# A change to a kernel

A Trainium2 kernel in raw Bass. Each change is traced through the code before it is run; then its result is given, and at the end why.

## The inputs

From the reference program:

~~~python
D_MODEL = 1024
BATCH = 1
SEQ = 128
DEPTH = 2
DEC_BATCH = 1
DEC_SEQ = 256
PAST_LEN = 128
GRID_W = 64
EPS = 1e-6
SSD_HEADS = 16
SSD_HEAD_DIM = 64
D_INNER = SSD_HEADS * SSD_HEAD_DIM
SSD_GROUPS = 2
HEADS_PER_GROUP = SSD_HEADS // SSD_GROUPS
SSD_STATE = 128
SSD_CONV = 3
SSD_CHUNK = 128
CONV_CH = D_INNER + 2 * SSD_GROUPS * SSD_STATE
MLA_HEADS = 16
Q_LORA = 384
KV_LORA = 256
QK_NOPE = 64
ROPE_DIM = 32
V_DIM = 64
ROPE_THETA = 10000.0
Q_BLOCK = 128
ATTN_SCALE = (QK_NOPE + ROPE_DIM) ** -0.5
FFT_GROUPS = 4
FFT_GROUP_W = 256
FFT_W = FFT_GROUPS * FFT_GROUP_W
D_FF = 2816
FFN_CONV = 3
N_BRANCH = 3
OFF_XBC = D_INNER
OFF_DT = OFF_XBC + CONV_CH
OFF_QD = OFF_DT + 2 * SSD_HEADS
OFF_KVD = OFF_QD + Q_LORA
OFF_FFT = OFF_KVD + KV_LORA + ROPE_DIM
IN_COLS = OFF_FFT + FFT_W
kernel_name = "hybrid_ssd_mla_fnet_diffusion_step"
~~~

The reference program's inputs, by name, type and shape:

~~~text
x_prompt: float32 [1, 128, 1024]
x_sample: float32 [1, 256, 1024]
cache_ckv: float32 [1, 2, 128, 256]
cache_kpe: float32 [1, 2, 128, 32]
state_ssm: float32 [1, 2, 2, 16, 64, 128]
c: float32 [1, 1024]
c_ctx: float32 [1024]
w_ada: float32 [2, 1024, 6144]
b_ada: float32 [2, 6144]
g_pre_mix: float32 [2, 1024]
g_post_mix: float32 [2, 1024]
g_pre_ffn: float32 [2, 1024]
g_post_ffn: float32 [2, 1024]
w_in: float32 [2, 1024, 4288]
w_gate: float32 [2, 1024, 3072]
b_gate: float32 [2, 3072]
w_o: float32 [2, 1024, 1024]
conv_ssd_w: float32 [2, 3, 1536]
conv_ssd_b: float32 [2, 1536]
dt_bias: float32 [2, 2, 16]
a_log: float32 [2, 2, 16]
d_skip: float32 [2, 16]
g_ssd_norm: float32 [2, 1024]
w_ssd_out: float32 [2, 1024, 1024]
g_q_norm: float32 [2, 384]
w_q_up: float32 [2, 384, 1536]
g_kv_norm: float32 [2, 256]
w_kv_up: float32 [2, 256, 2048]
w_mla_out: float32 [2, 1024, 1024]
w_fft_out: float32 [2, 1024, 1024]
w_up: float32 [2, 1024, 5632]
conv_ffn_w: float32 [2, 3, 5632]
conv_ffn_b: float32 [2, 5632]
w_down: float32 [2, 2816, 1024]
~~~

## The kernel

This version passes the check below. Parts that the changes do not touch are left out, as marked.

~~~python
from contextlib import ExitStack
import numpy as np
import concourse.bass as bass
from concourse import mybir
F32 = mybir.dt.float32
F32R = mybir.dt.float32r
BF16 = mybir.dt.bfloat16
ALU = mybir.AluOpType
ACT = mybir.ActivationFunctionType
AX = mybir.AxisListType
P = 128
LAYERS = 2
CTX, LAT, PAST = 128, 256, 128
T = CTX + LAT
# ... lines 15 to 17 left out
HEADS = 16
HALF = HEADS // 2
HD = 64
STATE = 128
ROPE = 32
# ... lines 23 to 32 left out
CHUNKS = T // P
# ... lines 34 to 38 left out
for _name, _count in (("proj", 18), ("z", 8), ("out_ssd", 16), ("heads0", 8), ("heads1", 8),
                      ("out_mla", 16), ("f", 8), ("out_fft", 16), ("w_o", 8),
                      ("up0", 22), ("down0", 11), ("up1", 22), ("down1", 11)):
    STAGES[_name] = (TILES, _count)
    TILES += _count
TURNS = TILES // RING
assert TILES % RING == 0
SIDE = 12
SIDE_TILES = 4
SIDE_SLOT = [0, 1, 2, 3, 0, 1, 0, 1, 0, 1, 0, 1]
SIDE_QUEUE = [0, 1, 2, 3, 0, 1, 0, 1, 0, 1, 0, 1]
SIDE_ARRIVED = [16, 16, 16, 32, 48, 48, 64, 64, 80, 80, 96, 96]
PARAMS = {}
N_PARAMS = 0
for _name, _count in (("b_ada", 48), ("g_pre_mix", 8), ("g_post_mix", 8), ("g_pre_ffn", 8), ("g_post_ffn", 8),
                      ("b_gate", 24), ("conv_w", 36), ("conv_b", 12), ("ffn_w", 132), ("ffn_b", 44),
                      ("d_skip", 8), ("g_ssd", 8), ("g_q", 3), ("g_kv", 2), ("dt_bias", 32), ("a_log", 32)):
    PARAMS[_name] = (N_PARAMS, _count)
# ... lines 57 to 63 stand in the diff
N_KEPT = CONSTS["dft_ch"][0]
N_DFT = N_CONSTS - N_KEPT
class Signal:
    def __init__(self, sem, per_layer):
        self.sem, self.per_layer = sem, per_layer
    def at(self, layer, n):
# ... lines 70 to 76 stand in the diff
    with ctx:
        def sb(name, shape, dt=F32):
            return ctx.enter_context(nc.sbuf_tensor(name, shape, dt))
        def sem(name):
            return ctx.enter_context(nc.semaphore(name))
        def signal(name, per_layer):
            return Signal(sem(name), per_layer)
        consts = sb("consts", [P, N_KEPT])
        params = sb("params", [P, N_PARAMS])
        raw = sb("raw", [P, RING, 1024])
        w_hi = sb("w_hi", [P, AHEAD, 1024], F32R)
        w_lo = sb("w_lo", [P, AHEAD, 1024], F32R)
        x = sb("x", [P, DB, T])
        cond_pad = sb("cond_pad", [P, DB, 32])
        mod = sb("mod", [P, DB, 2])
        cond = mod
        coef = sb("coef", [P, 6, DB, 2])
        h_hi = sb("h_hi", [P, DB, T], F32R)
        h_lo = sb("h_lo", [P, DB, T], F32R)
        in_hi = sb("in_hi", [P, DB * T + KVB * KEYS + QB * T], F32R)
        in_lo = sb("in_lo", [P, DB * T + KVB * KEYS + QB * T], F32R)
        y_hi, y_lo = (v[:, 0:FF_H * T].rearrange("p (k n) -> p k n", k=FF_H) for v in (in_hi, in_lo))
        kvq_hi, kvq_lo = (v[:, DB * T:] for v in (in_hi, in_lo))
        wide = sb("wide", [P, DB, T])
        mix = sb("mix", [P, DB, T])
        rstd = sb("rstd", [P, T])
        conv = sb("conv", [P, AHEAD, T])
        gate = sb("gate", [P, T])
        root = gate
        gated = sb("gated", [P, T])
        kpe = sb("kpe", [96, KEYS])
        ckv = sb("ckv", [P, KVB, KEYS])
        stat = sb("stat", [P, 8])
        region = sb("region", [P, 12 * 1024])
        def view(at, shape):
            n = int(np.prod(shape))
            v = region[:, at:at + n]
# ... lines 114 to 127 left out
        b_tok = view(4608, [CHUNKS, 256])
        cb = view(5376, [CHUNKS * 2, P])
        kpe_raw = region[:, 6144:6144 + CTX]
        xdt = view(6912, [2, D])
        decay = view(8960, [2 * HALF, P])
        h_state = view(8960, [2, D])
        x_end = view(6912, [2, D])
        off_tok = view(6912, [2, D])
        xs_tok = mix[:, :, :].rearrange(tok_major).rearrange("p (c n) -> p c n", c=CHUNKS)
        wide_tok = wide[:, :, :].rearrange(tok_major).rearrange("p (c n) -> p c n", c=CHUNKS)
        ctx_states = wide_tok
        scaled = wide_tok[:, 2, :]
        q_t = view(0, [HALF, T])
        k_t = view(3072, [HALF, KEYS])
        v_tok = view(7168, [4, HALF, HD])
        prob_t = view(9216, [3, PROB])
        prob = [wide[:, :, :].rearrange(tok_major)[:, i * PROB:(i + 1) * PROB] for i in range(2)]
        rot = conv
# ... lines 146 to 153 stand in the diff
        def mod_rows(g):
            if g == 4:
                return region[:, 12032:12032 + 2 * P]
            return dts[:, :, :].rearrange("p a b -> p (a b)")[:, g % 2 * 2 * P:(g % 2 + 1) * 2 * P]
        top, bias, total, share = ([dts[:, 8, 12 * i + 3 * j:12 * i + 3 * j + 3] for i in range(2)] for j in range(4))
# ... lines 159 to 164 stand in the diff
            return consts[:, at:at + n] if at < N_KEPT else dft[:, at - N_KEPT:at - N_KEPT + n]
        def param(name, i=0, n=1):
            at = PARAMS[name][0]
            return params[:, at + i:at + i + n]
        ident = const("ident")
        ones = const("ones")
        tri = [const("tri")[:, 0:P], const("tri")[:, P:2 * P]]
        dft_ch = const("dft_ch").rearrange("p (k n) -> p k n", k=2)
        dft_lat = const("dft_lat").rearrange("p (k s n) -> p k s n", k=2, s=2)
        dft_ctx = const("dft_ctx").rearrange("p (s n) -> p s n", s=2)
        cos, sin = const("cos"), const("sin")
        pick = const("pick")
# ... lines 177 to 215 left out
        silu_done = signal("silu_done", XBC_B + FF_B + DB)
        ag_value = signal("ag_value", FF_B)
        misc_copied = signal("misc_copied", 1)
        cache_in = signal("cache_in", 32)
        params_in = signal("params_in", 16)
        caches_free = signal("caches_free", 1)
        kpe_ready = signal("kpe_ready", 3)
        kpe_spread = signal("kpe_spread", 1)
        ckv_ready = signal("ckv_ready", 1)
        transposed = signal("transposed", CHUNKS)
        tok_ready = signal("tok_ready", CHUNKS)
        dt_turned = signal("dt_turned", 1)
# ... lines 228 to 233 stand in the diff
        decay_ready = signal("decay_ready", 4 * CHUNKS)
        weighted = signal("weighted", 4 * CHUNKS)
        y_diag = signal("y_diag", 4 * CHUNKS)
        y_added = signal("y_added", 2 * CHUNKS)
        state_in = signal("state_in", 16)
        ends_ready = signal("ends_ready", 4)
        states_made = signal("states_made", 4)
        new_state = signal("new_state", 2)
        state_out = signal("state_out", 32)
        state_next = signal("state_next", 2)
        off_made = signal("off_made", 4)
        off_ready = signal("off_ready", 4)
# ... lines 246 to 271 left out
        ch_made = signal("ch_made", CHUNKS * GROUPS)
        ch_taken = signal("ch_taken", CHUNKS * GROUPS)
# ... lines 274 to 283 left out
        dve_chain = signal("dve_chain", DVE_LINKS)
# ... lines 285 to 312 left out
        def spread(ap, n):
            return ap.unsqueeze(2).broadcast_to([ap.shape[0], ap.shape[1], n])
        def repeat(ap, n):
            return ap.unsqueeze(1).broadcast_to([ap.shape[0], n, ap.shape[1]])
        def dt_turn(pe, L):
            pe.wait_ge(misc_copied.sem, misc_copied.at(L, 1))
            settle(pe, pe_marks)
            for c in range(CHUNKS):
                m = pe.transpose(ps[:, 6, c * 32:(c + 1) * 32], dt_t[:, c * P:(c + 1) * P], ident[0:32, 0:32])
            m.then_inc(dt_turned.sem, 1)
        def cumulate(pe, L):
            pe.wait_ge(dt_ready.sem, dt_ready.at(L, 1))
            dta = dts[:, 1, :].rearrange("p (c d h) -> p c d h", c=CHUNKS, d=2)
# ... lines 326 to 331 stand in the diff
            def turn_tokens(n):
                c, at = TOKEN_ORDER[n]
                at *= 512
                cols = slice(c * P, (c + 1) * P)
                for b in range(10):
                    m = pe.transpose(flat[:, at + b * P:at + (b + 1) * P], xbc[:, b, cols], ident)
                m.then_inc(transposed.sem, 1)
            late_tile(0)
            pe.wait_ge(silu_done.sem, silu_done.at(L, 10))
            pe.wait_ge(rows_out.sem, rows_out.at(L, 5))
            pe.wait_ge(taken.sem, taken.at(L, STAGES["proj"][0] + 12 + AHEAD))
            turn_tokens(0)
            late_tile(1)
# ... lines 345 to 351 left out
            def state(n):
                d, c = STATES[n]
                pe.wait_ge(ends_ready.sem, ends_ready.at(L, n + 1))
                pe.wait_ge(tok_ready.sem, tok_ready.at(L, 2 if n == 0 else CHUNKS))
# ... lines 356 to 372 left out
            def chunk_products():
                pe.wait_ge(tok_ready.sem, tok_ready.at(L, CHUNKS))
                pe.wait_ge(silu_done.sem, silu_done.at(L, XBC_B))
                for c in range(CHUNKS):
# ... lines 377 to 384 left out
            late_tile(4)
            state(2)
            state(3)
            entering(0)
            pe.wait_ge(taken.sem, taken.at(L, STAGES["proj"][0] + 18 + AHEAD))
            for n in range(1, 4):
                entering(n)
            def rows(u):
                c, g, d = UNITS[u]
                if u >= 2:
                    pe.wait_ge(decay_ready.sem, decay_ready.at(L, u - 1))
                for h in range(HALF):
# ... lines 397 to 409 stand in the diff
                for b in range(DB):
                    m = pe.transpose(ps[:, 2 * c + b // 4, b % 4 * P:(b % 4 + 1) * P], off_tok[:, c, b * P:(b + 1) * P],
                                     ident)
                m.then_inc(off_turned.sem, 1)
            for u, (c, g, d) in enumerate(UNITS):
                if u + 1 < len(UNITS):
                    rows(u + 1)
                if u == 0:
                    pe.wait_ge(off_back.sem, off_back.at(L, 2))
                if d == 0 and u >= 8:
                    pe.wait_ge(y_added.sem, y_added.at(L, u // 2 - 3))
                pe.wait_ge(xdt_ready.sem, xdt_ready.at(L, u + 1))
                pe.wait_ge(weighted.sem, weighted.at(L, u + 1))
                for h in range(HALF):
                    half = h % 2 * HD
                    m = pe.matmul(ps[half:half + HD, (u // 2) % 4, h // 2 * P:(h // 2 + 1) * P],
                                  xdt[:, d, (g * HALF + h) * HD:(g * HALF + h + 1) * HD], decay[:, u % 2 * HALF + h, :],
                                  start=(d == 0 and h < 2), stop=(d == 1), skip_group_check=True)
                m.then_inc(y_diag.sem, 1)
        def head_bank(half, t):
            return 2 * ((t - STAGES[f"heads{half}"][0]) % 4)
        def head_tile(pe, L, half, i, product, weights, tile_in):
            t = STAGES[f"heads{half}"][0] + i
# ... lines 433 to 436 left out
            if half and i == 2:
                pe.wait_ge(p_out.sem, p_out.at(L, HALF))
            if half and i == 3:
                pe.wait_ge(y_lo_made.sem, y_lo_made.at(L, DB + HALF // 2))
# ... lines 441 to 444 left out
            elif i < 6:
# ... lines 446 to 448 left out
            else:
                for s in range(KEYS // P):
                    cols = slice(s * P, (s + 1) * P)
                    parts = []
                    for kk in range(KVB):
                        wh, wl = weights(t, 0, n=256, at=kk * 256)
                        parts.append((ckv_hi[:, kk, cols], ckv_lo[:, kk, cols], wh, wl))
                    m = product(ps[:, b + s // 2, (s % 2) * 256:(s % 2 + 1) * 256], parts)
            m.then_inc(used.sem, 1)
        def attention(pe, L, half, tile, done, fill):
            t0 = STAGES[f"heads{half}"][0]
# ... lines 460 to 468 left out
            base = half * HALF
            def scores(h):
                if h >= 2:
                    pe.wait_ge(exped.sem, exped.at(L, base + h - 1))
                for qt in range(CHUNKS):
# ... lines 474 to 478 left out
            def turn(h):
# ... lines 480 to 483 left out
                pe.transpose(flat[:, 2048:2048 + P], p[:, 0:P], ident)
                for qt in range(2):
                    for j in range(3):
                        at = 2048 + CTX + j * LAT + qt * P
                        m = pe.transpose(flat[:, at:at + P], p[:, CTX + qt * T + j * P:CTX + qt * T + (j + 1) * P], ident)
# ... lines 489 to 505 left out
            for h in range(HALF):
                if h + 2 < HALF:
# ... lines 508 to 511 left out
                if h == HALF - 2:
                    pe.wait_ge(exped.sem, exped.at(L, base + HALF - 1))
# ... lines 514 to 519 left out
            output(HALF // 2 - 1)
        def fourier(pe, L):
            pe.wait_ge(f_ready.sem, f_ready.at(L, DB))
            pe.wait_ge(dft_in.sem, dft_in.at(L, 16))
            for i in range(CHUNKS * GROUPS):
# ... lines 525 to 527 left out
                for kk in range(2):
                    m = pe.matmul(ps[:, 4 + i % 4, 0:257], wide[:, 2 * g + kk, c * P:(c + 1) * P], dft_ch[:, kk, :],
                                  start=(kk == 0), stop=(kk == 1))
                m.then_inc(ch_made.sem, 1)
            pe.wait_ge(ch_taken.sem, ch_taken.at(L, CHUNKS * GROUPS))
            def positions(bank, s, features):
                pe.matmul(bank[:, 0:CTX], features(0), dft_ctx[:, s, :], start=True, stop=True)
                for c in range(2):
                    m = pe.matmul(bank[:, CTX:T], features(1 + c), dft_lat[:, c, s, :], start=(c == 0), stop=(c == 1))
                return m
            for i in range(CHUNKS):
# ... lines 539 to 551 left out
        UNITS = [(c, g, d) for c in range(CHUNKS) for g in range(2) for d in range(2)]
# ... lines 553 to 592 left out
        def ssd_gates(L, act, refill):
            def body(t, turn, j, k, i, is_gate, buf):
                if not (isinstance(k, int) and k == 0):
# ... lines 596 to 602 left out
        def ssd_merge(L, low_weight):
            dve = nc.vector
            def body(t, turn, j, k, i, is_gate, buf):
                if is_gate:
                    if not (isinstance(k, int) and k == 0):
# ... lines 608 to 664 left out
        def ssd_act(L, act, refill):
# ... lines 666 to 679 left out
            act.activation(dts[:, 6, :], dts[:, 5, :], ACT.Exp)
            act.activation(dts[:, 4, :], dts[:, 2, :], ACT.Exp)
            act.activation(dts[:, 7, :], acum_ps[:, 96:192], ACT.Exp).then_inc(dt_exp.sem, 1)
# ... lines 683 to 692 left out
            for u, (c, g, d) in enumerate(UNITS):
# ... lines 694 to 698 left out
                for h in range(HALF):
                    at = c * 32 + d * 16 + g * HALF + h
                    m = act.activation(decay[:, u % 2 * HALF + h, :],
                                       ps[:, 4 + 2 * (u % 2) + h // 4, h % 4 * P:(h % 4 + 1) * P], ACT.Exp,
                                       bias=dts[:, 3, at:at + 1])
                m.then_inc(decay_ready.sem, 1)
        def attention_act(L, act, refill, half):
            t0 = STAGES[f"heads{half}"][0]
            def evict(half, i):
                t = STAGES[f"heads{half}"][0] + i
# ... lines 709 to 712 left out
                elif i in (1, 3):
# ... lines 714 to 717 left out
                elif i < 6:
# ... lines 719 to 726 left out
            base = half * HALF
            def exponent(h):
# ... lines 729 to 732 left out
                for qt in range(CHUNKS):
# ... lines 734 to 745 left out
            for h in range(HALF):
                out_turned(h)
                if h + 2 < HALF:
                    exponent(h + 2)
                if h == HALF - 1 and half == 0:
# ... lines 751 to 755 left out
            o_hi(L, base // 2 + HALF // 2 - 1)
# ... lines 757 to 759 left out
        def y_los(L, n, value):
            dve = nc.vector
            for k in range(DB):
                dve.wait_ge(y_hi_made.sem, y_hi_made.at(L, n * DB + k + 1))
                dve.tensor_tensor(y_lo[:, k, :], value(k), y_hi[:, k, :].bitcast(F32), ALU.subtract)\
                   .then_inc(y_lo_made.sem, 1)
        def merge(L, stage, branch):
            dve = nc.vector
            def low_weight(t, j):
                dve.wait_ge(hi_made.sem, hi_made.at(L, t + AHEAD + 1))
                dve.tensor_tensor(w_lo[:, j % AHEAD, :], raw[:, (j + AHEAD) % RING, :],
                                  w_hi[:, j % AHEAD, :].bitcast(F32), ALU.subtract).then_inc(lo_made.sem, 1)
            def body(t, turn, j, k, i, is_gate):
# ... lines 773 to 778 left out
                bank = ps[:, 2 * (j % 2), 0:T]
                dve.wait_ge(mixed.sem, mixed.at(L, i + (1 + (branch - 1) * DB)))
                dve.tensor_tensor(gated[:, :], gate[:, :], bank, ALU.mult).then_inc(taken.sem, 1)
# ... lines 782 to 785 left out
        def per_chunk(ap):
            return ap.rearrange("p (c n) -> p c n", c=CHUNKS)
        def dt_magnitude(L, dve, link):
            dt, mag = dts[:, 0, :], dts[:, 2, :]
            dve.wait_ge(dt_in.sem, dt_in.at(L, 1))
            link(L, dve.tensor_tensor(per_chunk(dt), per_chunk(dt), repeat(param("dt_bias", 0, 32), CHUNKS), ALU.add))
            link(L, dve.tensor_scalar(mag, dt, -1.0, None, ALU.mult))
            dve.tensor_tensor(mag, mag, dt, ALU.max).then_inc(dt_abs.sem, 1)
        def step_sizes(L, dve, link, part):
            dt, dta, _, e, ea_log, s2 = (dts[:, i, :] for i in range(6))
            poly = dts[:, 8, :]
            if part == 0:
                dve.wait_ge(dt_exp.sem, dt_exp.at(L, 1))
                link(L, dve.tensor_scalar(s2, e, 2.0, None, ALU.add))
                link(L, dve.reciprocal(s2, s2))
                link(L, dve.tensor_tensor(e, e, s2, ALU.mult))
                link(L, dve.tensor_tensor(s2, e, e, ALU.mult))
                link(L, dve.tensor_scalar(poly, s2, 1.0 / 17, None, ALU.mult))
                for q in (15, 13, 11, 9, 7, 5, 3):
                    link(L, dve.scalar_tensor_tensor(out=poly, in0=poly, scalar=1.0 / q, in1=s2, op0=ALU.add,
                                                     op1=ALU.mult))
                return
            link(L, dve.scalar_tensor_tensor(out=poly, in0=poly, scalar=1.0, in1=e, op0=ALU.add, op1=ALU.mult))
            link(L, dve.tensor_scalar(dt, dt, 0.0, None, ALU.max))
            link(L, dve.scalar_tensor_tensor(out=dt, in0=poly, scalar=2.0, in1=dt, op0=ALU.mult, op1=ALU.add))
# ... lines 811 to 821 stand in the diff
            for d in range(2):
                m = dve.tensor_copy(acum.rearrange("p (c d h) -> p c d h", c=CHUNKS, d=2)[:, :, d, :],
                                    acum_ps[:, d * 48:(d + 1) * 48].rearrange("p (c h) -> p c h", c=CHUNKS))
# ... lines 825 to 830 stand in the diff
            exp_end, exp_all, poly = (dts[:, i, :] for i in (6, 7, 8))
            dve.wait_ge(dt_exp.sem, dt_exp.at(L, 2))
            def heads(v):
                return v.rearrange("p (h n) -> p h n", n=HD)
            def at_heads(table, d, c):
                return spread(table[:, c * 32 + d * 16:c * 32 + d * 16 + 16], HD)
            link(L, dve.tensor_tensor(poly, dt, exp_end, ALU.mult))
            for n, (d, c) in enumerate(STATES):
                if n == 0:
                    dve.wait_ge(tok_ready.sem, tok_ready.at(L, 2))
                if n == 2:
                    late_take(3)
                    dve.wait_ge(cb_made.sem, cb_made.at(L, 1))
                    link(L, dve.tensor_copy(cb[:, :, :], flat[:, 4 * 512:4 * 512 + 768]
                                            .rearrange("p (i n) -> p i n", n=P)))
                    dve.wait_ge(tok_ready.sem, tok_ready.at(L, CHUNKS))
# ... lines 847 to 850 left out
                dve.tensor_tensor(heads(x_end[:, n % 2, :]), heads(xs_tok[:, c, :]), at_heads(poly, d, c), ALU.mult)\
# ... lines 852 to 855 left out
            for n, (d, c) in enumerate(ENTERING):
                off = flat[:, 2048 + 1024 * (n % 2):3072 + 1024 * (n % 2)]
                dve.wait_ge(off_made.sem, off_made.at(L, n + 1))
                if n < 2:
                    dve.tensor_tensor(heads(off_tok[:, c - 1, :]), heads(off), at_heads(exp_a, d, c), ALU.mult)\
                       .then_inc(off_ready.sem, 1)
                    link(L, dve.tensor_tensor(heads(h_state[:, d, :]), heads(h_state[:, d, :]), at_heads(exp_all, d, c),
# ... lines 863 to 865 left out
                else:
                    link(L, dve.tensor_tensor(heads(scaled), heads(off), at_heads(exp_a, d, c), ALU.mult))
# ... lines 868 to 879 left out
            def x_dt(u):
                c, g, d = UNITS[u]
                cols = slice(g * 512, (g + 1) * 512)
                at = c * 32 + d * 16 + g * HALF
                dve.tensor_tensor(heads(xdt[:, d, cols]), heads(xs_tok[:, c, cols]), spread(dt[:, at:at + HALF], HD),
# ... lines 885 to 899 left out
            for u, (c, g, d) in enumerate(UNITS):
                dve.wait_ge(decay_ready.sem, decay_ready.at(L, u + 1))
                buf = decay[:, u % 2 * HALF:(u % 2 + 1) * HALF, :]
                dve.tensor_tensor(buf, buf, repeat(cb[:, 2 * c + g, :], HALF), ALU.mult).then_inc(weighted.sem, 1)
# ... lines 904 to 906 left out
                elif u + 3 < len(UNITS):
# ... lines 908 to 912 left out
            dve.wait_ge(y_added.sem, y_added.at(L, 2 * CHUNKS))
        def attention_dve(L, dve, link, split, tick_taken, half):
            t0 = STAGES[f"heads{half}"][0]
            def take(half, i):
                t = STAGES[f"heads{half}"][0] + i
# ... lines 918 to 924 left out
                elif i in (1, 3):
# ... lines 926 to 928 left out
                    dve.tensor_tensor(rot[:, 0, :], ps[:, b, 0:T], cos, ALU.mult).then_inc(q_rot.sem, 1)
                    dve.tensor_tensor(rot[:, 1, :], ps[:, b + 1, 0:T], sin, ALU.mult).then_inc(q_rot.sem, 1)
# ... lines 931 to 933 left out
                elif i < 6:
# ... lines 935 to 945 left out
            base = half * HALF
            def o_lo(b):
                dve.wait_ge(y_hi_made.sem, y_hi_made.at(L, DB + b + 1))
                dve.tensor_tensor(y_lo[:, b, :], ps[:, 6 + b % 2, 0:T], y_hi[:, b, :].bitcast(F32), ALU.subtract)\
# ... lines 950 to 970 left out
            for h in range(HALF):
                if h:
                    even(h)
                if h + 2 < HALF:
# ... lines 975 to 979 left out
            o_lo(base // 2 + HALF // 2 - 2)
            if half == 0:
                take(1, 1)
            o_lo(base // 2 + HALF // 2 - 1)
# ... lines 984 to 998 left out
        def _(pool):
# ... lines 1000 to 1002 left out
            def side_load(L, g):
                if g < 4:
                    pool.wait_ge(side_used.sem, side_used.at(L, min(g, 1) + 1))
                elif g == 4:
                    pool.wait_ge(h_lo_made.sem, h_lo_made.at(L, DB))
                elif g == 5:
                    pool.wait_ge(y_added.sem, y_added.at(L, 2 * CHUNKS))
                elif g == 6:
# ... lines 1011 to 1018 left out
                elif g in (4, 5):
# ... lines 1020 to 1032 left out
            for L in range(LAYERS):
# ... lines 1034 to 1054 left out
                pool.tensor_copy(k_t[64:96, :, :], repeat(kpe[64:96, :], HALF)).then_inc(kpe_spread.sem, 1)
# ... lines 1056 to 1069 left out
        def _(pe):
# ... lines 1071 to 1083 left out
            def tile_product(t, j, hi, lo, parts=None, banks=2):
                for kk in range(DB):
                    if parts:
                        pe.wait_ge(parts[0].sem, parts[1] + kk)
# ... lines 1088 to 1090 left out
            def project(L, stage, hi, lo, parts=None, banks=2):
                def body(t, turn, j, k):
                    tile_in(L, t, 2 if isinstance(k, int) else banks)
                    tile_product(t, j, hi, lo, parts if isinstance(k, int) and k == 0 else None, banks)
                if parts and STAGES[stage][0] % RING == 0:
# ... lines 1096 to 1098 left out
            def added_sum(L, which):
                pe.wait_ge(added.sem, added.at(L, (which + 1) * (DB - 1)))
                pe.matmul(ps[:, 7, 0:T], ones, mix[:, 0, :], start=True, stop=True).then_inc(sums.sem, 1)
            def norm_sum(L, n, sq, order=None, between={}, bank=7):
                blocks = NORM_BLOCKS[n - 1]
                order = order or range(blocks)
                for i in range(blocks):
# ... lines 1106 to 1108 left out
                    m = pe.matmul(ps[:, bank, 0:T], ones, sq[:, order[i], :], start=(i == 0), stop=(i == blocks - 1))
                    if i == blocks - 1:
                        m.then_inc(sums.sem, 1)
            def out_project(L, stage, branch):
                def body(t, turn, j, k):
                    if branch == 1 and isinstance(k, int) and k == 0:
                        return
                    tile_in(L, t)
                    first = isinstance(k, int) and k == 1
# ... lines 1118 to 1121 left out
            def side(L, g):
                queue = side_in[SIDE_QUEUE[g]]
                pe.wait_ge(queue.sem, queue.at(L, SIDE_ARRIVED[g]))
                for kk in range(DB // 2):
                    for i in range(SIDE_TILES):
                        if g == 3:
                            tile = side_spare[0][:, i * 1024:(i + 1) * 1024] if i < 3 else side_spare[1]
                        elif g in (4, 5):
# ... lines 1130 to 1135 left out
            def columns(L, g):
# ... lines 1137 to 1140 left out
                for p in range(2):
                    m = pe.matmul(mod_cols[v % 2][:, 8 * (g % 2) + 4 * p:8 * (g % 2) + 4 * p + 4],
                                  mod_rows(g)[:, p * P:(p + 1) * P], pick, start=True, stop=True)
# ... lines 1144 to 1147 left out
            with pe.Fori(0, LAYERS) as L:
                side(L, 0)
                side(L, 1)
                pe.wait_ge(caches_free.sem, caches_free.at(L, 1))
                columns(L, 0)
                columns(L, 1)
                side(L, 2)
                columns(L, 2)
                norm_sum(L, 1, wide, None, {5: lambda: side(L, 3)})
                columns(L, 3)
                t0 = STAGES["proj"][0]
                tile_in(L, t0)
                tile_product(t0, 0, h_hi, h_lo, (h_lo_made, h_lo_made.at(L, 1)), 4)
                def conv_tile(t, turn, j, k):
                    if isinstance(k, int) and k == 1:
# ... lines 1163 to 1168 stand in the diff
                    tile_product(t, j, h_hi, h_lo, None, 4)
                lagged(pe, t0 + 1, XBC_B, conv_tile)
                def late_tile(i):
                    t = t0 + 1 + XBC_B + i
                    tile_in(L, t, 4 if i < 2 else 2)
                    for kk in range(DB):
                        m = product(ps[:, LATE_BANKS[i], 0:T], [(*weights(t % RING, kk), h_hi[:, kk, :], h_lo[:, kk, :])],
                                    first=(kk == 0), last=(kk == DB - 1))
                    m.then_inc(used.sem, 1)
                ssd(pe, L, late_tile)
                pe.wait_ge(y_added.sem, y_added.at(L, 2 * CHUNKS - 1))
                def z_tile(t, turn, j, k):
                    if k == 2:
                        norm_sum(L, 2, latent_squares)
                        norm_sum(L, 3, latent_squares[:, KVB:, :], bank=5)
# ... lines 1184 to 1189 left out
                def ssd_out(t, turn, j, k, i, is_gate, buf):
                    tile_in(L, t)
                    first = isinstance(k, int) and k == 2
# ... lines 1193 to 1221 left out
                for half in range(2):
# ... lines 1223 to 1251 left out
                    m = pe.matmul(ps[0:1, 6, 510:511], ones[:, 0:1], ones[:, 0:1], start=True, stop=True)
# ... lines 1253 to 1255 left out
                for n in range(DB):
                    pe.wait_ge(squares.sem, squares_at(L, 7, n + 1))
                    pe.matmul(ps[:, 7, 0:T], ones, last_squares[n % 4], start=(n == 0), stop=(n == DB - 1))\
                      .then_inc(last_summed.sem, 1)
        @block.scalar
        def _(act):
# ... lines 1262 to 1304 left out
            with act.Fori(0, LAYERS) as L:
# ... lines 1306 to 1322 left out
                def proj(t, turn, j, k):
                    if isinstance(k, int) and k == 3:
                        act.wait_ge(dt_abs.sem, dt_abs.at(L, 1))
                        act.activation(dts[:, 3, :], dts[:, 2, :], ACT.Exp, scale=-1.0)
                        act.activation(dts[:, 4, 0:32], param("a_log", 0, 32), ACT.Exp).then_inc(dt_exp.sem, 1)
                    refill(L, t, turn, j)
                    if not (isinstance(k, int) and k < 2):
                        act.wait_ge(silu_done.sem, silu_done.at(L, k - 1))
                    centre(L, j, "conv_w", "conv_b", k)
                    if not (isinstance(k, int) and k == 0):
                        xbc_silu(j + 1, k - 1)
                    if isinstance(k, int) and k == 1:
                        act.wait_ge(dt_turned.sem, dt_turned.at(L, 1))
                        act.activation(dts[:, 0, :], ps[:, 6, 0:96], ACT.Copy).then_inc(dt_in.sem, 1)
                t0 = STAGES["proj"][0]
                refill(L, t0, t0 // RING, t0 % RING)
                bank = ps[:, tile_bank(t0, 4), :]
                act.activation(dt_t[:, :], bank[0:32, 0:T], ACT.Copy)
                act.activation(kpe_raw[64:96, :], bank[64:96, 0:CTX], ACT.Copy).then_inc(misc_copied.sem, 1)
# ... lines 1342 to 1345 left out
                def z_tile(t, turn, j, k):
# ... lines 1347 to 1357 left out
                    elif k == 2:
# ... lines 1359 to 1362 left out
                    elif k == 5:
# ... lines 1364 to 1367 left out
                    elif k == 6:
# ... lines 1369 to 1394 left out
                for i in range(CHUNKS * GROUPS):
# ... lines 1396 to 1439 left out
                for half in range(2):
# ... lines 1441 to 1448 left out
                    def up(t, turn, j, k, a, i, half=half, base=base):
                        refill(L, t, turn, j)
                        first = isinstance(k, int)
# ... lines 1452 to 1480 left out
        def _(dve):
            steps = [0]
            def link(L, ins):
                steps[0] += 1
                ins.then_inc(dve_chain.sem, 1)
                dve.wait_ge(dve_chain.sem, dve_chain.at(L, steps[0]))
            def split(L, t, turn, j):
                dve.wait_ge(hi_made.sem, hi_made.at(L, t + AHEAD + 1))
                dve.tensor_tensor(w_lo[:, j % AHEAD, :], raw[:, (j + AHEAD) % RING, :],
                                  w_hi[:, j % AHEAD, :].bitcast(F32), ALU.subtract).then_inc(lo_made.sem, 1)
            def lo_part(out, value, hi):
                return dve.tensor_tensor(out, value, hi.bitcast(F32), ALU.subtract)
            def tick_taken():
                after(dve).then_inc(taken.sem, 1)
            def norm(L, n):
                dve.wait_ge(roots.sem, roots.at(L, n))
                link(L, dve.reciprocal(rstd[:, :], root[:, :]))
# ... lines 1498 to 1515 left out
            def vector(L, v):
# ... lines 1517 to 1524 left out
                if kind == 1:
                    link(L, dve.scalar_tensor_tensor(
                        out=out, in0=mod[:, :, :], scalar=1.0,
                        in1=spread(param(("g_pre_mix", "g_pre_ffn")[which], 0, DB), 2), op0=ALU.add, op1=ALU.mult))
                elif kind == 2:
                    link(L, dve.tensor_tensor(out, mod[:, :, :],
# ... lines 1531 to 1547 left out
            def taps(L, n, j, w_name, k, last):
                dve.wait_ge(conv_mid.sem, conv_mid.at(L, n + 1))
                bank, buf = ps[:, tile_bank(j, 4), :], conv[:, j % 2, :]
                for lo, hi in SEGS:
                    m = dve.scalar_tensor_tensor(out=buf[:, lo + 1:hi], in0=bank[:, lo:hi - 1],
                                                 scalar=param_at(w_name, k, 3, 0), in1=buf[:, lo + 1:hi],
                                                 op0=ALU.mult, op1=ALU.add)
                m.then_inc(conv_left.sem, 1)
                dve.wait_ge(conv_left.sem, conv_left.at(L, n + 1))
                for lo, hi in SEGS:
                    m = dve.scalar_tensor_tensor(out=buf[:, lo:hi - 1], in0=bank[:, lo + 1:hi],
                                                 scalar=param_at(w_name, k, 3, 2), in1=buf[:, lo:hi - 1],
                                                 op0=ALU.mult, op1=ALU.add)
                m.then_inc(conv_done.sem, 1)
                dve.wait_ge(conv_done.sem, conv_done.at(L, n + 1))
                tick_taken()
            for _ in range(2):
                after(dve).then_inc(side_used.sem, 1)
            after(dve).then_inc(caches_free.sem, 1)
            dve.wait_ge(loaded, 48)
# ... lines 1568 to 1576 stand in the diff
                   .then_inc(lo_made.sem, 1)
            for _ in range(AHEAD):
                tick_taken()
            for _ in range(DB):
                after(dve).then_inc(x_ready.sem, 1)
            with dve.Fori(0, LAYERS) as L:
                dve.wait_ge(params_in.sem, params_in.at(L, 16))
                dve.wait_ge(cols_made.sem, cols_made.at(L, 4))
                settle(dve, dve_marks)
                vector(L, 0)
                vector(L, 1)
                after(dve).then_inc(cols_used.sem, 1)
                norm(L, 1)
# ... lines 1590 to 1592 left out
                bank = ps[:, tile_bank(t0, 4), :]
                dve.tensor_tensor(gated[64:96, :], bank[32:64, 0:T], sin[32:64, :], ALU.mult).then_inc(kpe_ready.sem, 1)
                dve.tensor_tensor(kpe[64:96, 0:T], bank[64:96, 0:T], cos[64:96, :], ALU.mult).then_inc(kpe_ready.sem, 1)
                dve.wait_ge(kpe_ready.sem, kpe_ready.at(L, 2))
                tick_taken()
                split(L, t0, t0 // RING, t0 % RING)
                dve.tensor_tensor(kpe[64:96, 0:T], kpe[64:96, 0:T], gated[64:96, :], ALU.add).then_inc(kpe_ready.sem, 1)
                def conv_tile(t, turn, j, k):
                    split(L, t, turn, j)
                    taps(L, k, j, "conv_w", k, None)
                    if isinstance(k, int):
                        if k == 2:
                            dt_magnitude(L, dve, link)
                        elif k == 3:
                            step_sizes(L, dve, link, 0)
                        elif k == 4:
# ... lines 1609 to 1614 stand in the diff
                    into = ckv[:, i, 0:T] if i < KVB else q_raw[i - KVB]
                    dve.wait_ge(used.sem, used.at(L, t + 1))
                    dve.tensor_copy(into, ps[:, LATE_BANKS[i], 0:T]).then_inc(taken.sem, 1)
                    split(L, t, t // RING, t % RING)
                late_take(0)
                late_take(1)
                ssd_dve(L, dve, link, late_take)
                def z_tile(t, turn, j, k):
                    dve.wait_ge(silu_done.sem, silu_done.at(L, XBC_B + k + 1))
                    dve.tensor_tensor(wide[:, k, :], wide[:, k, :], conv[:, j % 2, :], ALU.mult).then_inc(y_value.sem, 1)
                    tick_taken()
                    split(L, t, turn, j)
                    if k >= 2:
# ... lines 1628 to 1630 left out
                    elif k == 3:
                        for i in range(KVB):
                            link(L, dve.scalar_tensor_tensor(out=ckv[:, i, 0:T], in0=ckv[:, i, 0:T], scalar=param("g_kv", i),
# ... lines 1634 to 1637 left out
                    elif k == 4:
                        dve.wait_ge(roots.sem, roots.at(L, 3))
                        link(L, dve.reciprocal(rstd[:, :], gated[:, :]))
                    elif k == 5:
# ... lines 1642 to 1644 left out
                    elif k == 6:
# ... lines 1646 to 1662 left out
                attention_dve(L, dve, link, split, tick_taken, 0)
                attention_dve(L, dve, link, split, tick_taken, 1)
# ... lines 1665 to 1668 left out
                def sums_of_halves(g):
# ... lines 1670 to 1672 left out
                    dve.tensor_tensor(wide[:, 2 * g + 1, :], u, v, ALU.subtract).then_inc(uv_taken.sem, 1)
# ... lines 1674 to 1701 left out
                for half in range(2):
# ... lines 1703 to 1705 left out
                    def up(t, turn, j, k, a, i, half=half):
                        split(L, t, turn, j)
                        taps(L, k + (XBC_B + half * FF_B), j, "ffn_w", k + half * FF_B, None)
                        if a:
                            if not (isinstance(i, int) and i == 0):
                                ag_lo(i - 1)
                        else:
                            if not (isinstance(i, int) and i == 0):
# ... lines 1714 to 1744 left out
            assert steps[0] == DVE_LINKS, steps
def dft(n, scale):
    i = np.arange(n)
    angle = 2 * np.pi * ((i[:, None] * i[None, :]) % n) / n
    return np.cos(angle) * scale, np.sin(angle) * scale
def rope_swap():
    q = ROPE // 4
    i = np.arange(ROPE)
    second = (i // q) % 2 == 1
    return np.where(second, i - q, i + q), np.where(second, 1.0, -1.0)
def constant_tables():
    out = np.zeros((P, N_CONSTS), np.float32)
    def put(name, value):
        at, n = CONSTS[name]
        out[:, at:at + n] = np.asarray(value, np.float64).reshape(P, n)
    i = np.arange(P)
# ... lines 1761 to 1766 stand in the diff
    c, s = dft(LAT, LAT ** -0.5)
    put("dft_lat", np.stack([c, -s], 1).reshape(2, P, 2, LAT).transpose(1, 0, 2, 3))
    c, s = dft(CTX, CTX ** -0.5)
    put("dft_ctx", np.stack([c, -s], 1))
    quarter = ROPE // 4
    inv = (10000.0 ** (-np.arange(quarter, dtype=np.float32) / quarter)).astype(np.float32)
    t = np.arange(LAT)
    pos = np.stack([t // 64, t % 64]).astype(np.float32)
    f = np.arange(ROPE)
    angle = (pos[f // (2 * quarter)] * inv[f % quarter][:, None]).astype(np.float32).astype(np.float64)
    _, sign = rope_swap()
    cos = np.concatenate([np.ones((ROPE, CTX)), np.cos(angle)], 1)
    sin = np.concatenate([np.zeros((ROPE, CTX)), np.sin(angle) * sign[:, None]], 1)
    put("cos", np.tile(cos, (4, 1)))
    put("sin", np.tile(sin, (4, 1)))
    return out
def pack_weights(w):
    tiles = np.zeros((LAYERS * TILES, P, 1024), np.float32)
    swap, _ = rope_swap()
    n = np.arange(P)
    mirror = (GROUP_W * np.arange(GROUPS)[:, None] + np.concatenate([n, [P], GROUP_W - n[1:]])[None, :]).reshape(-1)
    o_xbc, o_dt, o_q, o_kv, o_f = 1024, 1024 + 1536, 1024 + 1536 + 32, 1024 + 1536 + 32 + QL, \
        1024 + 1536 + 32 + QL + KVL + ROPE
    for layer in range(LAYERS):
        w_in, w_gate, w_up = w["w_in"][layer], w["w_gate"][layer], w["w_up"][layer]
        def put(stage, k, m):
            tile = tiles[layer * TILES + STAGES[stage][0] + k]
            m = m.transpose(1, 0, 2).reshape(P, -1)
            tile[:, :m.shape[1]] = m
        def cols(matrix, at, n=P):
            return matrix[:, at:at + n].reshape(-1, P, n)
        for k in range(XBC_B):
            put("proj", 1 + k, cols(w_in, o_xbc + k * P))
        pe = w_in[:, o_kv + KVL:o_kv + KVL + ROPE]
        put("proj", 0, np.concatenate([w_in[:, o_dt:o_dt + 32], pe[:, swap], pe, pe], 1).reshape(-1, P, P))
        for k in range(KVB):
            put("proj", XBC_B + 1 + k, cols(w_in, o_kv + k * P))
        for k in range(QB):
            put("proj", XBC_B + 1 + KVB + k, cols(w_in, o_q + k * P))
        for k in range(DB):
            put("z", k, cols(w_in, k * P))
            put("f", k, cols(w_in, o_f + k * P))
            put("w_o", k, cols(w["w_o"][layer], k * P))
            for b, name in enumerate(("ssd", "mla", "fft")):
                w_out = w[f"w_{name}_out"][layer]
                at = (max(2 * k - 1, 0), min(2 * k + 2, 2 * DB - 1)) if name == "ssd" else (2 * k, 2 * k + 1)
                put(f"out_{name}", at[0], cols(w_gate, b * D + k * P))
                put(f"out_{name}", at[1], cols(w_out[mirror] if name == "fft" else w_out, k * P))
        q_up = w["w_q_up"][layer].reshape(QB, P, HEADS, HD + ROPE)
        kv_up = w["w_kv_up"][layer].reshape(KVB, P, HEADS, 2 * HD)
        for half in range(2):
            for i in range(2):
                h = half * HALF + 4 * i
                plain = q_up[:, :, h:h + 4, :HD].reshape(QB, P, 2, 2 * HD).transpose(2, 0, 1, 3)
                pe = q_up[:, :, h:h + 4, HD:]
                pe = np.stack([pe.reshape(QB, P, P), pe[..., swap].reshape(QB, P, P)])
                put(f"heads{half}", 2 * i, plain.reshape(2 * QB, P, P))
                put(f"heads{half}", 2 * i + 1, pe.reshape(2 * QB, P, P))
            for i in range(2):
                h = half * HALF + 4 * i
                k_part = kv_up[:, :, h:h + 4, :HD].reshape(KVB, P, 2, 2 * HD).transpose(2, 0, 1, 3)
                put(f"heads{half}", 4 + i, k_part.reshape(2 * KVB, P, P))
                put(f"heads{half}", 6 + i, kv_up[:, :, h:h + 4, HD:].reshape(KVB, P, 4 * HD))
            for i in range(FF_H):
                b = half * FF_H + i
                put(f"up{half}", 2 * i, cols(w_up, b * P))
                put(f"up{half}", 2 * i + 1, cols(w_up, (FF_B + b) * P))
                put(f"down{half}", i, w["w_down"][layer][b * P:(b + 1) * P].reshape(1, P, D))
# ... lines 1835 to 1838 left out
def pack_params(w):
    out = np.zeros((LAYERS, P, N_PARAMS), np.float32)
    def put(name, value):
        at, n = PARAMS[name]
        out[:, :, at:at + n] = value.transpose(1, 0, 2)
    def columns(v):
        return v.reshape(LAYERS, -1, P).transpose(2, 0, 1)
    for name in ("b_ada", "g_pre_mix", "g_post_mix", "g_pre_ffn", "g_post_ffn", "b_gate"):
        put(name, columns(w[name]))
    put("g_ssd", columns(w["g_ssd_norm"]))
    put("g_q", columns(w["g_q_norm"]))
    put("g_kv", columns(w["g_kv_norm"]))
    put("conv_b", columns(w["conv_ssd_b"]))
    put("conv_w", w["conv_ssd_w"].reshape(LAYERS, 3, XBC_B, P).transpose(3, 0, 2, 1).reshape(P, LAYERS, -1))
    put("ffn_b", w["conv_ffn_b"].reshape(LAYERS, 2, FF_B, P).transpose(3, 0, 2, 1).reshape(P, LAYERS, -1))
    put("ffn_w", w["conv_ffn_w"].reshape(LAYERS, 3, 2, FF_B, P).transpose(4, 0, 3, 2, 1).reshape(P, LAYERS, -1))
    put("d_skip", columns(np.repeat(w["d_skip"], HD, axis=1)))
    put("dt_bias", np.broadcast_to(w["dt_bias"].reshape(1, LAYERS, 32), (P, LAYERS, 32)))
    put("a_log", np.broadcast_to(w["a_log"].reshape(1, LAYERS, 32), (P, LAYERS, 32)))
# ... lines 1858 to 1860 left out
def kernel(**inputs):
    import concourse.bacc as bacc
    from concourse.bass_utils import run_bass_kernel_spmd
    w = {k: np.ascontiguousarray(v) for k, v in inputs.items()}
    arrays = {
        "in_x": feature_major(np.concatenate([w["x_prompt"][0], w["x_sample"][0]], 0)),
        "in_cond": feature_major(np.stack([w["c_ctx"], w["c"][0]])),
# ... lines 1868 to 1875 left out
    arrays = {k: np.ascontiguousarray(v) for k, v in arrays.items()}
# ... lines 1877 to 1894 left out
~~~

## The check

Each version is built for the chip and then run in the instruction-level simulator with its race detector on. The run must end, and the outputs must be finite and agree with the reference within bounds. A version can fail by a data race, a semaphore race, a deadlock, NaN or inf, wrong values, a read of memory that it has not written, or a refusal by the build. The simulator fills memory that was never written with NaN and refuses most reads of bytes that still belong to an earlier tile.

## Change 1, to the kernel above

~~~diff
--- before.py
+++ after.py
@@ -57,7 +57,7 @@
     N_PARAMS += _count
 CONSTS = {}
 N_CONSTS = 0
-for _name, _count in (("ident", 128), ("tri", 256), ("ones", 128), ("cos", T), ("sin", T), ("pick", 4), ("dft_ch", 2 * 257),
+for _name, _count in (("ident", 128), ("tri", 256), ("ones", 128), ("cos", T), ("sin", T), ("pick", 4), ("heads", 16), ("dft_ch", 2 * 257),
                       ("dft_lat", 2 * 2 * 256), ("dft_ctx", 2 * 128)):
     CONSTS[_name] = (N_CONSTS, _count)
     N_CONSTS += _count
@@ -70,7 +70,7 @@
         return layer * self.per_layer + n
 NORM_BLOCKS = (DB, KVB, QB, DB, DB, DB, DB)
 DOWN_LAST = ((3, 0, 1, 2, 4, 5, 7, 6), (7, 4, 0, 1, 2, 3, 5, 6))
-DVE_LINKS = 41
+DVE_LINKS = 40
 def build_program(nc, a_x, a_cond, a_state, a_ckv, a_kpe, a_params, a_consts, a_weights, a_ada,
                   o_x, o_ckv, o_kpe, o_state):
     ctx = ExitStack()
@@ -146,8 +146,8 @@
         f_ch = view(0, [CHUNKS, GROUPS, 257])
         dft = view(12288 - N_DFT, [N_DFT])
         dts = sb("dts", [P, 9, CHUNKS * 32])
-        dta_parts = sb("dta_parts", [P, 3, CHUNKS * 32], BF16)
-        tri_bf = sb("tri_bf", [P, 2, P], BF16)
+        acum_parts = sb("acum_parts", [P, 3, CHUNKS * 32], BF16)
+        heads_bf = sb("heads_bf", [P, 16], BF16)
         far_bf = sb("far_bf", [P, 2, P], BF16)
         ident_bf = sb("ident_bf", [P, P], BF16)
         dt_t = gated[0:32, :]
@@ -159,6 +159,7 @@
         ps = ctx.enter_context(nc.psum_tensor("ps", [P, 8, 512], F32))
         flat = ps[:, :, :].rearrange("p b n -> p (b n)")
         acum_ps = ps[:, 6, 96:96 + 192]
+        acum_rows = region[:, 6656:6656 + T // 2].bitcast(BF16)
         mod_cols = [ps[:, 4, T + 16 * i:T + 16 * (i + 1)] for i in range(2)]
         def const(name):
             at, n = CONSTS[name]
@@ -228,6 +229,9 @@
         dt_in = signal("dt_in", 1)
         dt_ready = signal("dt_ready", 1)
         acum_sums = signal("acum_sums", 1)
+        acum_split = signal("acum_split", 1)
+        acum_turned = signal("acum_turned", 1)
+        acum_rows_in = signal("acum_rows_in", 1)
         cb_made = signal("cb_made", 1)
         xdt_ready = signal("xdt_ready", 4 * CHUNKS)
         rows_made = signal("rows_made", 4 * CHUNKS)
@@ -326,6 +330,14 @@
             for d in range(2):
                 pe.matmul(acum_ps[:, d * 48:(d + 1) * 48], tri[d], dta[:, :, d, :], start=True, stop=True)
             pe.matmul(acum_ps[:, 96:192], ones, dts[:, 1, :], start=True, stop=True).then_inc(acum_sums.sem, 1)
+        def turn_acum(pe, L):
+            pe.wait_ge(acum_split.sem, acum_split.at(L, 1))
+            for c in range(CHUNKS):
+                for d in range(2):
+                    at = c * 32 + d * 16
+                    m = pe.matmul(ps[64 * d:64 * d + 48, 7, c * P:(c + 1) * P], acum_parts[:, :, at:at + 16], ident_bf[:, :],
+                                  start=True, stop=True)
+            m.then_inc(acum_turned.sem, 1)
         TOKEN_ORDER = [(2, 3), (0, 0), (1, 3)]
         LATE_BANKS = (1, 7, 6, 7, 6)
         def ssd(pe, L, late_tile):
@@ -397,13 +409,13 @@
                     bank = ps[:, 4 + 2 * (u % 2) + h // 4, :]
                     if h % 4 == 0:
                         pe.matmul(bank, ident_bf[:, :], repeat(far_bf[:, d, :], 4), start=True, stop=False)
-                    at = c * 32 + d * 16 + g * HALF + h
-                    for i in range(3):
-                        m = pe.matmul(bank[:, h % 4 * P:(h % 4 + 1) * P],
-                                      dta_parts[:, i, at:at + 1].broadcast_to([P, P]), tri_bf[:, d, :],
-                                      start=False, stop=(h % 4 == 3 and i == 2))
+                    at = g * HALF + h
+                    m = pe.matmul(bank[:, h % 4 * P:(h % 4 + 1) * P],
+                                  heads_bf[64 * d:64 * d + 48, at:at + 1].broadcast_to([48, P]),
+                                  acum_rows[64 * d:64 * d + 48, c * P:(c + 1) * P], start=False, stop=(h % 4 == 3))
                 m.then_inc(rows_made.sem, 1)
             pe.wait_ge(off_ready.sem, off_ready.at(L, 3))
+            pe.wait_ge(acum_rows_in.sem, acum_rows_in.at(L, 1))
             rows(0)
             pe.wait_ge(off_ready.sem, off_ready.at(L, 4))
             for c in range(2):
@@ -811,11 +823,6 @@
             dve.scalar_tensor_tensor(out=per_chunk(dta), in0=per_chunk(dt), scalar=-1.0,
                                      in1=repeat(ea_log[:, 0:32], CHUNKS), op0=ALU.mult, op1=ALU.mult)\
                .then_inc(dt_ready.sem, 1)
-            dve.wait_ge(dt_ready.sem, dt_ready.at(L, 1))
-            link(L, dve.tensor_copy(dta_parts[:, 0, :], dta))
-            link(L, dve.tensor_tensor(s2, dta, dta_parts[:, 0, :], ALU.subtract))
-            link(L, dve.tensor_copy(dta_parts[:, 1, :], s2))
-            link(L, dve.tensor_tensor(dta_parts[:, 2, :], s2, dta_parts[:, 1, :], ALU.subtract))
         def cumulated(L, dve, link):
             acum, minus_acum, end = dts[:, 2, :], dts[:, 3, :], dts[:, 5, :]
             dve.wait_ge(acum_sums.sem, acum_sums.at(L, 1))
@@ -825,6 +832,16 @@
             link(L, m)
             dve.tensor_scalar(minus_acum, acum, -1.0, None, ALU.mult)
             dve.tensor_tensor(end, acum_ps[:, 96:192], acum, ALU.subtract).then_inc(to_end.sem, 1)
+            rest = dts[:, 8, :]
+            link(L, dve.tensor_copy(acum_parts[:, 0, :], acum))
+            link(L, dve.tensor_tensor(rest, acum, acum_parts[:, 0, :], ALU.subtract))
+            link(L, dve.tensor_copy(acum_parts[:, 1, :], rest))
+            dve.tensor_tensor(acum_parts[:, 2, :], rest, acum_parts[:, 1, :], ALU.subtract).then_inc(acum_split.sem, 1)
+        def take_acum_rows(L, dve):
+            dve.wait_ge(acum_turned.sem, acum_turned.at(L, 1))
+            for d in range(2):
+                m = dve.tensor_copy(acum_rows[64 * d:64 * d + 48, :], ps[64 * d:64 * d + 48, 7, 0:T])
+            m.then_inc(acum_rows_in.sem, 1)
         def ssd_dve(L, dve, link, late_take):
             dt = dts[:, 0, :]
             acum, minus_acum, exp_a, end = (dts[:, i, :] for i in (2, 3, 4, 5))
@@ -1163,6 +1180,8 @@
                         dt_turn(pe, L)
                     if isinstance(k, int) and k == 6:
                         cumulate(pe, L)
+                    if isinstance(k, int) and k == 9:
+                        turn_acum(pe, L)
                     if isinstance(k, int) and k == XBC_B - 1:
                         side(L, 4)
                     tile_in(L, t, 2 if isinstance(k, int) and k < 3 else 4)
@@ -1568,9 +1587,9 @@
             dve.memset(cond_pad[:, :, 2:32], 0.0).then_inc(cond_ready, 1)
             dve.memset(stat[:, 7:8], EPS).then_inc(ready, 1)
             for d in range(2):
-                dve.tensor_copy(tri_bf[:, d, :], tri[d])
                 dve.tensor_scalar(far_bf[:, d, :], tri[d], 1.0, 1e30, ALU.subtract, ALU.mult)
             dve.tensor_copy(ident_bf[:, :], ident)
+            dve.tensor_copy(heads_bf[:, :], const("heads"))
             for t in range(AHEAD):
                 dve.wait_ge(hi_made.sem, t + 1)
                 dve.tensor_tensor(w_lo[:, t, :], raw[:, t, :], w_hi[:, t, :].bitcast(F32), ALU.subtract)\
@@ -1609,6 +1628,8 @@
                             step_sizes(L, dve, link, 1)
                         elif k == 6:
                             cumulated(L, dve, link)
+                        elif k == 9:
+                            take_acum_rows(L, dve)
                 lagged(dve, t0 + 1, XBC_B, conv_tile)
                 def late_take(i):
                     t = t0 + 1 + XBC_B + i
@@ -1761,6 +1782,7 @@
     put("ident", np.eye(P))
     put("tri", np.concatenate([i[:, None] <= i[None, :], i[:, None] >= i[None, :]], 1))
     put("ones", np.ones((P, P)))
+    put("heads", (i[:, None] % 64 < 48) & (i[:, None] % 16 == np.arange(16)[None, :]))
     put("pick", (i[:, None] // 64 == np.arange(4)[None, :] // 2) & (i[:, None] % 32 == np.arange(4)[None, :] % 2))
     c, s = dft(GROUP_W, GROUP_W ** -0.5)
     put("dft_ch", np.concatenate([c[:, P:P + 1], c[:, 0:P], s[:, 0:P]], 1).reshape(2, P, 257).transpose(1, 0, 2))
~~~

### Trace

1. The diff, hunk by hunk.
   - CONSTS gains "heads" (16 columns) ahead of dft_ch.
   - DVE_LINKS goes from 41 to 40.
   - `dta_parts` becomes `acum_parts`; `tri_bf` goes, `heads_bf` [128,16] comes.
   - `acum_rows` is a bf16 view of region columns 6656 to 6847.
   - Three signals are added: acum_split, acum_turned, acum_rows_in.
   - `turn_acum` has PE write bank 7, columns 0 to 383, partitions 0-47 and 64-111.
   - `rows` uses K=48 matmuls, with a new wait before `rows(0)`.
   - `step_sizes` loses a wait and four links; `cumulated` gains the split; `take_acum_rows` is new.
   - Calls are placed at k==9 on PE and DVE, and initialisation and the table are adjusted.

2. Constants. "heads" stands before dft_ch, so `N_KEPT = CONSTS["dft_ch"][0]` grows by 16 and `const("heads")` takes the `consts` branch. N_DFT stays 514+1024+256 = 1794. `put` receives (128,1) & (128,16), which is (128,16), and reshapes cleanly. SBUF per partition: +64 bytes of consts, +32 of heads_bf, -512 of tri_bf. Space shrinks.

3. Links. Removed: copy, subtract, copy, subtract, each in `link`, so 4. Added: copy, subtract, copy in `link`, so 3; the last subtract increments acum_split instead. 41-4+3 = 40, so the assertion holds.

4. Does the removed `dt_ready` wait protect another DVE read? The removed lines were the printed DVE readers of dta in this part. PE still waits in `cumulate` with `pe.wait_ge(dt_ready.sem, ...)`. Nothing printed loses its ordering.

5. The split on DVE. `link(L, m)` completes acum before `link(... acum_parts[:, 0, :], acum)`. Part 0 is linked before `rest`, `rest` before part 1, part 1 before the final subtract. The Trainium skill's VectorE page warns that a same-engine read-after-write needs a semaphore; each such pair here has one. `rest` is dts row 8, whose poly value was last read at k==4 under links. `poly` is rewritten in ssd_dve much later, behind waits. mod_rows 0 to 3 cover flat dts columns 0 to 511, so row 8 (768 on) is clear of them.

6. Values. For c=1, d=1: at=48, and the stationary operand is [128,3,16], giving 48 output rows in order part*16+head. The output is `ps[64:112, 7, 128:256]`, and against `ident_bf` it holds part values by token. Bf16 values times 1 are exact in fp32, and the DVE copy back to bf16 is exact. `heads` selects rows with i%16 == head and i%64 < 48; for head 10 at d=1 these are partitions 74, 90, 106, the three parts. The sum is acum[token] on every output partition, just what the old product of dta and tri gave. Index `g * HALF + h` runs 0 to 15. Three bf16 parts hold about 24 bits. Values agree.

7. Operand legality. Output starts are 0 and 64 with 48 partitions; lhsT and rhs in `rows` both start at 64*d. All operands are bf16 with fp32 PSUM output. The free size is 128 within one bank. DVE copies bank 7 to SBUF with matching starts. Rows 48-63 and 112-127 are never written, and never read either.

8. Do different row tiles write one PSUM bank? UNITS has d innermost, so u%2 equals d. d=0 uses banks 4 and 5, d=1 uses 6 and 7; row tile 0 and row tile 64 never share a bank. The seeding matmul is full height and comes first on each bank, with start=True, and each following one has start=False. In `turn_acum` every matmul is its own start/stop group, so clearing bits does no harm.

9. Bank 7 afterwards. Bank 7 is next written by `late_tile(1)`. Is DVE's read finished? Before `turn_tokens(0)` PE waits `taken` at 0+12+AHEAD. AHEAD ticks are initial, t0 gives 1, and conv k gives 2+k, so 12 means conv k=10 was ticked. DVE issues `take_acum_rows` in body k==9, before taps of k=10 and its tick, and VectorE is strict FIFO. The write is ordered. Bank 7 before k=9 was used by norm_sum 1, whose result feeds rstd and h_lo; PE waited on h_lo_made. The bank of `side(L, 4)` is left out; the `rows_out` wait before turning into banks 3 to 5 fits a bank there.

10. Could the new waits cycle? PE k=6 issues `cumulate`, then its tile. DVE k=6 needs that tile and acum_sums, then signals acum_split. PE waits for it before tile 9, with tiles 7 and 8 already issued; DVE at k=6 needs neither. DVE k=9 needs acum_turned, issued ahead of PE tile 9. No cycle. Each signal increments once per layer, matching `at(L, 1)`.

11. Is k==9 an integer in `lagged`? That body is left out. Known integers must include 1, 2, 3, 4, 6 and 11. If k=7 to 10 were a rolled turn with symbolic k, neither call would be emitted and PE would wait for acum_rows_in for ever. The guards show that symbolic k exists for some stages; the 12-tile stage has at most two whole turns after its head if RING is 4. The printed lines do not decide this.

12. Region 6656 to 6847. cb ends at 5376+768 = 6144, kpe_raw at 6272, and xdt begins at 6912, so the printed SSD views leave it free. Lines 114 to 127 are left out. k_t covers 3072 to 7167 and so overlaps; pool's spread into `k_t[64:96]` also overlaps cb and xdt, which are in use up to the last unit's weighting and product. Its wait is unseen, yet a correct one for xdt comes after the last `rows`. In the next layer, the write at k==9 follows all attention use.

13. Visibility to PE. `acum_rows_in` is waited on before `rows(0)`; its increment is on the second copy, and DVE completes in order, so both halves are covered. heads_bf and ident_bf are written before the DVE loop, ahead of both signals.

14. Weighing. No printed line yields a fault. The riskiest new access is DVE's read of bank 7 ahead of `late_tile(1)`, closed by the `taken` wait at 12+AHEAD. What remains is the unseen rolling in `lagged` (a hang) and an unseen region view (a race). The forecast is a pass.

Verdict before the run: it passes the check (chance of passing: 77 in 100).

### Result

The version was refused by the build.

~~~text
AssertionError: matmul: the stationary operand (lhsT) lowers to [[288, 128], [96, 3], [1, 16]], which must be a [K, M] pattern with exactly one free dimension (got 3 dims including the partition dim); slice or rearrange lhsT so its free dims merge (the compiler back end: "RHS AP can only have one free dimension")
  line 591, in sub_stage: body(r * RING + (t + j), r + t // RING, j, r * RING + (t + j - first))
  line 599, in <lambda>: sub_stage(eng, first + RING, count - RING, lambda t, turn, j, k: body(t, turn, j, k + RING))
  line 1184, in conv_tile: turn_acum(pe, L)
  line 338, in turn_acum: m = pe.matmul(ps[64 * d:64 * d + 48, 7, c * P:(c + 1) * P], acum_parts[:, :, at:at + 16], ident_bf[:, :],
~~~

## Trying a fix

The build refuses the stationary operand of `turn_acum`. `acum_parts` is [P, 3, 96], so its partition step is 288. The slice `acum_parts[:, :, at:at + 16]` leaves parts as [96, 3] and heads as [1, 16]. These merge only if the part step is 16, but it is 96. The new `pe.matmul` line set this off. The old `dta_parts[:, i, at:at + 1]` operand had one free dimension after its broadcast. Step 6 of the trace counted 48 columns without testing that they merge. A repair can store the three parts of one (c, d) side by side, giving 48 contiguous columns. Three 16-row products would need outputs starting at partitions 16 and 32, so the layout is the place to change. The `heads_bf` operand in `rows` keeps a single free dimension.

~~~diff
--- before.py
+++ after.py
@@ -147,5 +147,5 @@
         dft = view(12288 - N_DFT, [N_DFT])
         dts = sb("dts", [P, 9, CHUNKS * 32])
-        acum_parts = sb("acum_parts", [P, 3, CHUNKS * 32], BF16)
+        acum_parts = sb("acum_parts", [P, CHUNKS * 2, 48], BF16)
         heads_bf = sb("heads_bf", [P, 16], BF16)
         far_bf = sb("far_bf", [P, 2, P], BF16)
@@ -335,6 +335,5 @@
             for c in range(CHUNKS):
                 for d in range(2):
-                    at = c * 32 + d * 16
-                    m = pe.matmul(ps[64 * d:64 * d + 48, 7, c * P:(c + 1) * P], acum_parts[:, :, at:at + 16], ident_bf[:, :],
+                    m = pe.matmul(ps[64 * d:64 * d + 48, 7, c * P:(c + 1) * P], acum_parts[:, 2 * c + d, :], ident_bf[:, :],
                                   start=True, stop=True)
             m.then_inc(acum_turned.sem, 1)
@@ -833,9 +832,10 @@
             dve.tensor_scalar(minus_acum, acum, -1.0, None, ALU.mult)
             dve.tensor_tensor(end, acum_ps[:, 96:192], acum, ALU.subtract).then_inc(to_end.sem, 1)
-            rest = dts[:, 8, :]
-            link(L, dve.tensor_copy(acum_parts[:, 0, :], acum))
-            link(L, dve.tensor_tensor(rest, acum, acum_parts[:, 0, :], ALU.subtract))
-            link(L, dve.tensor_copy(acum_parts[:, 1, :], rest))
-            dve.tensor_tensor(acum_parts[:, 2, :], rest, acum_parts[:, 1, :], ALU.subtract).then_inc(acum_split.sem, 1)
+            whole, rest = (dts[:, i, :].rearrange("p (s n) -> p s n", n=16) for i in (2, 8))
+            part = [acum_parts[:, :, 16 * i:16 * (i + 1)] for i in range(3)]
+            link(L, dve.tensor_copy(part[0], whole))
+            link(L, dve.tensor_tensor(rest, whole, part[0], ALU.subtract))
+            link(L, dve.tensor_copy(part[1], rest))
+            dve.tensor_tensor(part[2], rest, part[1], ALU.subtract).then_inc(acum_split.sem, 1)
         def take_acum_rows(L, dve):
             dve.wait_ge(acum_turned.sem, acum_turned.at(L, 1))
~~~

`acum_parts[:, 2 * c + d, :]` is one run of 48 elements, so it has one free dimension. Row order stays part * 16 + head, which the `heads` table expects. The vector operands are all [128, 6, 16], the tile is still 288 elements, and the links still number 40. The call stack shows `turn_acum` was reached, so k == 9 is emitted on PE. The refusal may have hidden a fault in the 48-row products of `rows` or in the region view, whose neighbours are partly unseen. A pass is likelier. Chance of passing: 80 in 100.

The patched version passed the check.

The pass confirms that the regrouped layout builds and that its values agree. It also clears the two later risks of the forecast for this check, the 48-row products and the region view. The patch cures the operand for the check, adds no wait and gives up no part of the change. The three hunks ran only together, and the patched version was not run on a chip. No other printed operand needs mending.

## Why change 1 failed

The message states the rule that decides the case: a stationary operand must be a [K, M] pattern with exactly one free dimension. Two free dims of more than one element each count as one only where the outer step equals the inner count times the inner step. Before the change each product took one column of one part, broadcast along the free axis, so no step between parts entered the operand.

On a chip. The build refuses this version, so no program exists and nothing reaches a chip.

The trace in hindsight. Step 7 went wrong. It says "All operands are bf16 with fp32 PSUM output" and checks start partitions, free size and bank, but never the number of free dims of lhsT. Step 6 had already written the shape down, "the stationary operand is [128,3,16]", and went on to the values, assuming that any three-by-sixteen slice could serve as 48 columns.

Step 11 left open whether k==9 is an integer in `lagged`. The traceback passes from `conv_tile` into `turn_acum`, so the PE guard held. The pass of the patched version settles the DVE side: without `take_acum_rows`, PE would wait for `acum_rows_in` for ever. The same run met no race over the region view that step 12 left open.

Step 14 repeats the miss of step 7. Its line "No printed line yields a fault" is false, because the fault stands in the printed declaration of `acum_parts` and in the printed operand of `turn_acum`.

To carry over. When a change gives a matmul a multi-dim slice as lhsT, write out its [step, count] pairs and check that the free dims merge into one, which, for two dims of more than one element each, needs the outer step to equal the inner count times the inner step.
